# A change to a kernel

A Trainium2 kernel in raw Bass. Each change is traced through the code before it is run; then its result is given, and at the end why.

## The inputs

From the reference program:

~~~python
D_MODEL = 1024
BATCH = 1
SEQ = 256
DEPTH = 1
A_HEADS = 8
A_HEAD_DIM = 64
A_WIDTH = A_HEADS * A_HEAD_DIM
DILATED_PATTERNS = ((128, 1), (512, 4), (2048, 16))
BAND_BLOCK = 128
B_HEADS = 4
QK_NOPE_DIM = 128
QK_ROPE_DIM = 64
QK_HEAD_DIM = QK_NOPE_DIM + QK_ROPE_DIM
V_HEAD_DIM = 128
Q_LORA_RANK = 256
KV_LORA_RANK = 256
B_WIDTH = B_HEADS * V_HEAD_DIM
ROPE_THETA = 10000.0
Q_BLOCK = 128
MIX_WIDTH = A_WIDTH + B_WIDTH
IN_PROJ_WIDTH = 3 * A_WIDTH + Q_LORA_RANK + KV_LORA_RANK + QK_ROPE_DIM
NUM_BUCKETS = 32
MAX_DISTANCE = 2048
N_EXPERTS = 32
TOP_K = 4
D_FF = D_MODEL
SWIGLU_LIMIT = 7.0
SWIGLU_ALPHA = 1.702
EXPERT_BLOCK = 256
RMS_EPS = 1e-6
kernel_name = 'hybrid_dilated_mla_moe_block'
_drawn_inputs = setup_inputs
def setup_inputs(seed: int = 0) -> dict:
    key = jax.random.key(seed)
    ks = jax.random.split(key, 20)
    f32 = jnp.float32
    def nrm(k, shape, scale):
        return jax.random.normal(k, shape, f32) * scale
    def gain(k, shape):
        return 1.0 + 0.02 * jax.random.normal(k, shape, f32)
    L = DEPTH
    return {
        'x': nrm(ks[0], (BATCH, SEQ, D_MODEL), 1.0),
        'attn_norm_g': gain(ks[1], (L, D_MODEL)),
        'w_in': nrm(ks[2], (L, D_MODEL, IN_PROJ_WIDTH), D_MODEL ** -0.5),
        'a_q_norm_g': gain(ks[3], (L, A_HEAD_DIM)),
        'a_k_norm_g': gain(ks[4], (L, A_HEAD_DIM)),
        'rel_bias': nrm(ks[5], (NUM_BUCKETS, A_HEADS), 0.5),
        'q_a_norm_g': gain(ks[6], (L, Q_LORA_RANK)),
        'w_q_b': nrm(ks[7], (L, Q_LORA_RANK, B_HEADS * QK_HEAD_DIM), Q_LORA_RANK ** -0.5),
        'kv_a_norm_g': gain(ks[8], (L, KV_LORA_RANK)),
        'w_kv_b': nrm(ks[9], (L, KV_LORA_RANK, B_HEADS * (QK_NOPE_DIM + V_HEAD_DIM)), KV_LORA_RANK ** -0.5),
        'b_q_norm_g': gain(ks[10], (L, QK_HEAD_DIM)),
        'b_k_norm_g': gain(ks[11], (L, QK_HEAD_DIM)),
        'w_out': nrm(ks[12], (L, MIX_WIDTH, D_MODEL), MIX_WIDTH ** -0.5),
        'ffn_norm_g': gain(ks[13], (L, D_MODEL)),
        'router_w': nrm(ks[14], (L, D_MODEL, N_EXPERTS), D_MODEL ** -0.5),
        'router_b': nrm(ks[15], (L, N_EXPERTS), 0.01),
        'w_gate_up': nrm(ks[16], (L, N_EXPERTS, D_MODEL, 2 * D_FF), D_MODEL ** -0.5),
        'b_gate_up': nrm(ks[17], (L, N_EXPERTS, 2 * D_FF), 0.02),
        'w_down': nrm(ks[18], (L, N_EXPERTS, D_FF, D_MODEL), D_FF ** -0.5),
        'b_down': nrm(ks[19], (L, N_EXPERTS, D_MODEL), 0.02),
    }
def setup_inputs(seed=0):
    import zlib
    import numpy as np
    out = dict(_drawn_inputs(seed))
    spreads = {}
    factors = {'attn_norm_g': 3.108,
     'a_q_norm_g': 2.935,
     'a_k_norm_g': 6.662,
     'q_a_norm_g': 4.427,
     'b_q_norm_g': 3.984,
     'b_k_norm_g': 4.424,
     'b_gate_up': 5.194,
     'b_down': 21.341,
     'kv_a_norm_g': 3.209,
     'ffn_norm_g': 2.863,
     'router_b': 10.185}
    for name, (base, spread) in spreads.items():
        noise = np.random.default_rng([zlib.crc32(name.encode()), seed]).standard_normal(out[name].shape)
        drawn = base * np.exp(spread * noise) if base else spread * noise
        out[name] = jnp.asarray(drawn.astype(out[name].dtype))
    for name, factor in factors.items():
        out[name] = (out[name] * factor).astype(out[name].dtype)
    return out
~~~

## The kernel

This version passes the check below. Parts that the changes do not touch are left out, as marked.

~~~python
from contextlib import ExitStack
import numpy as np
import concourse.bass as bass
from concourse import mybir
F32 = mybir.dt.float32
BF16 = mybir.dt.bfloat16
I32 = mybir.dt.int32
ALU = mybir.AluOpType
ACT = mybir.ActivationFunctionType
AX = mybir.AxisListType.X
P = 128
SEQ, D = 256, 1024
TT = SEQ // P
KD = D // P
HALF = 512
# ... lines 16 to 25 left out
BUCKETS, MAX_DIST = 32, 2048
NEG = -1e30
LOW = -3e38
SLOT = 64
# ... lines 30 to 35 left out
def constants():
    eye = np.eye(P, dtype=np.float32)
    iota = np.tile(np.arange(1, 65, dtype=np.float32), (P, 1))
    before = np.triu(np.ones((P, P), np.float32), 1)
# ... lines 40 to 43 left out
    ang = np.arange(SEQ, dtype=np.float32)[:, None] * inv[None, :]
# ... lines 45 to 51 left out
    d = P + np.arange(P)[:, None] - np.arange(SEQ)[None, :]
    df = np.maximum(d, 1).astype(np.float32)
    half = BUCKETS // 2
    log_b = half + (np.log(df / half) / np.float32(np.log(MAX_DIST / half)) * half).astype(np.int32)
    bucket = np.where(d < half, np.maximum(d, 0), np.minimum(log_b, BUCKETS - 1))
# ... lines 57 to 61 left out
class Steps:
    def __init__(self, sem, names):
        self.sem, self.names, self.next = sem, list(names), 0
# ... lines 65 to 67 left out
    def done(self, name, instruction):
        assert self.names[self.next] == name, (self.names[self.next], name)
        self.next += 1
        instruction.then_inc(self.sem, 1)
def laid_out(v, bucket):
# ... lines 73 to 84 left out
    return {
# ... lines 86 to 92 left out
        "rel_bias": v["rel_bias"][bucket].transpose(0, 2, 1).reshape(P, A_HEADS * SEQ),
        "w_q_b": by_partition(v["w_q_b"][0]),
        "w_kv_b": by_partition(v["w_kv_b"][0]),
        "w_out0": by_partition(w_out[:, 0:HALF]),
        "w_out1": by_partition(w_out[:, HALF:D]),
        "router_w": by_partition(v["router_w"][0]),
        "w_gate_up": v["w_gate_up"][0],
        "b_gate_up": v["b_gate_up"][0].reshape(EXPERTS, 2, P, 2, 4).transpose(1, 3, 0, 2, 4).reshape(P, HALF),
# ... lines 101 to 103 left out
def layer_kernel(nc, x, x_t, vectors, rope_gains, w_ck_rows, w_q_rows, w_v_rows, rel_bias, w_q_b, w_kv_b, w_out0, w_out1, router_w,
                 w_gate_up, b_gate_up, w_down, b_down, c_all, c_count, out):
    with ExitStack() as ctx:
        def sb(name, shape, dt=F32):
            return ctx.enter_context(nc.sbuf_tensor(name, shape, dt))
        def sem(name):
            return ctx.enter_context(nc.semaphore(name))
        ring = sb("ring", [P, 2 * KD * 2 * FF])
        dring = sb("dring", [P, 2 * KD * D])
        GU = [ring[:, b * KD * 2 * FF:(b + 1) * KD * 2 * FF].rearrange("p (k n) -> p k n", k=KD) for b in range(2)]
        DN = [dring[:, b * KD * D:(b + 1) * KD * D].rearrange("p (k n) -> p k n", k=KD) for b in range(2)]
        late = dring[:, KD * D:]
        xs = late[:, 4096:6144].rearrange("p (t n) -> p t n", t=TT)
        hn = sb("hn", [P, TT, D])
        work = sb("work", [P, 4352])
        ident = sb("ident", [P, P])[:, :]
        iota = sb("iota", [P, 64])[:, :]
        eye3 = sb("eye3", [P, EXPERTS])[:, :]
        b_gu = sb("b_gu", [P, HALF])[:, :]
        st = sb("st", [P, 128])
        rt = sb("rt", [P, 192])
        vecs = sb("vecs", [P, 64])
        gains, ffn_gain_pk, router_bias = vecs[:, 0:24], vecs[:, 24:32], vecs[:, 32:64]
        onehot = sb("onehot", [P, 2, SLOT])
        minus_half = sb("minus_half", [P, 1])
        slot_e = sb("slot_e", [1, SLOTS], I32)
        turns = sb("turns", [1, 2], I32)
        w0 = 0
        def wcut(n):
            nonlocal w0
            w0 += n
            return work[:, w0 - n:w0]
        GT, y_flat, xe_flat, sel_flat, selG_flat, hT, gu_flat = (wcut(n) for n in (256, 1024, 1024, 256, 256, 512, 1024))
        assert w0 == 4352
        y_sb = y_flat.rearrange("p (h n) -> p h n", h=2)
# ... lines 139 to 144 stand in the diff
        rope_flat = work[:, 2304:2816]
        rs0 = rope_flat[:, 0:256].rearrange("p (h r) -> p h r", h=B_HEADS)
        rs1 = rope_flat[:, 256:512].rearrange("p (h r) -> p h r", h=B_HEADS)
        hT_last = xe_flat[:, 0:512]
        w_router = hT[:, 0:256].rearrange("p (k e) -> p k e", k=KD)
        k_rot = hT[:, 256:384].rearrange("p (t r) -> p t r", t=TT)
        rope_g = hT[:, 384:512]
        gq_rope, gk_rope = hT[:, 384:448], hT[:, 448:512]
        causal = gu_flat[:, 0:256]
        cos2 = gu_flat[:, 256:384].rearrange("p (t r) -> p t r", t=TT)
        sin2 = gu_flat[:, 384:512].rearrange("p (t r) -> p t r", t=TT)
        before, ones = gu_flat[:, 640:768], gu_flat[:, 768:896]
        row_id, expert_id = gu_flat[:, 896:897], gu_flat[:, 897:897 + EXPERTS]
        GROUPS = 4
        GROUP = KD * 2 * FF // GROUPS
        def chunks_of(g, chunks=NCHUNK, groups=GROUPS):
            return range(g * chunks // groups, (g + 1) * chunks // groups)
        def group(t, g):
            return t[:, g * GROUP:(g + 1) * GROUP].rearrange("p (k n) -> p k n", k=KD)
        w_v, w_q = (group(ring, g) for g in range(2))
        CE_HALF = CE_W // 2
        w_ck = ring[:, 2 * GROUP:2 * GROUP + KD * CK_W].rearrange("p (k n) -> p k n", k=KD)
        w_out_sb = [group(dring, g) for g in range(2)]
        T = ring[:, KD * 2 * FF:]
        t0 = 0
        def tcut(n):
# ... lines 171 to 174 left out
        qTa = tcut(4 * SEQ).rearrange("p (h t) -> p h t", h=4)
        kTa = tcut(4 * SEQ).rearrange("p (h t) -> p h t", h=4)
        qTn = tcut(4 * SEQ).rearrange("p (h t) -> p h t", h=4)
        kTn = tcut(4 * SEQ).rearrange("p (h t) -> p h t", h=4)
        qTr = tcut(4 * SEQ)[:, 0:2 * SEQ].rearrange("p (h t) -> p h t", h=2)
        kTr = tcut(4 * SEQ)[:, 0:2 * SEQ].rearrange("p (h t) -> p h t", h=2)
        bias_a = tcut(A_HEADS * SEQ).rearrange("p (h t) -> p h t", h=A_HEADS)
# ... lines 182 to 186 left out
        counts = T[:, 512:512 + SEQ]
        x_in = T[:, 1024:1024 + KD + KD * SEQ]
# ... lines 189 to 241 left out
        PAIR = 2 * SLOT
        FINE = 3
        y_out = ring[:, 0:2 * D].rearrange("p (t n) -> p t n", t=TT)
        bank = [ctx.enter_context(nc.psum_tensor(f"bank{i}", [P, HALF], F32)) for i in range(8)]
# ... lines 246 to 258 left out
        place_of = {(t, h): (n, j) for n, (t, hs) in heads_of.items() for j, h in enumerate(hs)}
# ... lines 260 to 267 left out
        ps_gate, ps_up, ps_a, ps_b = (bank[(len(jobs) + n) % 8] for n in range(4, 8))
        jobs += [(n, "dve", n if n[:4] != "rank" else f"posr{n[4]}") for n in tail]
        tail_done = ("oP00", "oP10", "hT00", "oP01", "hT10", "hT01", "oP11a", "lg0", "oP11b", "rank0", "oP11", "hT11", "lg1", "rank1")
        job_at = {n: i for i, (n, _, _) in enumerate(jobs)}
        def bank_of(name):
            return bank[bank_at[job_at[name]]]
        gate_of, up_of, down_of = (ps_gate, ps_a), (ps_up, ps_b), (ps_up, ps_a)
        y_acc = [[bank_of(f"oP{t}{h}") for h in range(2)] for t in range(TT)]
        pe_steps, dve_steps, act_steps, pool_steps = sem("pe_steps"), sem("dve_steps"), sem("act_steps"), sem("pool_steps")
        def first_home(k):
            ps, k0 = (ps_gate, 0) if k < 2 else (ps_a, 2) if k < 6 else (ps_b, 6)
            return ps, (k - k0) * PAIR
# ... lines 280 to 290 left out
        DVE = Steps(dve_steps,
                    ["busy"] + [f"xg{k}" for k in range(KD)] + ["rx0", "rx1", "ga", "gb", "rc0", "cT0", "rc1", "cT1"]
                    + [f"{n}{t}" for t in range(2) for n in ("sumq", "rq", "sumk", "addk", "rk", "sumA", "rAq", "rAk", "nscale", "kpe", "kscale")]
                    + [f"{n}{t}" for t in range(2) for n in ("tnq", "taq")]
                    + [f"s0h{h}" for h in range(0, 4)] + ["max00"] + [f"s0h{h}" for h in range(4, 8)] + ["max01"]
                    + [f"s0h{h}" for h in range(8, 12)] + ["max02"]
# ... lines 297 to 301 left out
                    + [f"{n}0" for n in ("max8_", "top", "nm1_", "rep", "mask")]
                    + ["posr0", "sel00", "oP11", "hT11", "r21", "x_zero2", "lg1"]
                    + [f"{n}1" for n in ("max8_", "top", "nm1_", "rep", "mask")]
                    + ["posr1", "sel01", "y_seed11", "cnt", "x1", "x2", "x3"]
                    + [f"{n}{t}" for t in range(2) for n in ("gm", "gden", "grd", "gate")]
                    + ["cum", "td", "tge", "tlt", "tA", "tR", "tE"]
                    + ["table", "pairsum", "turns_fetch", "turns_less",
                       "slots_e", "main_e", "first_m", "first"])
        POOL = Steps(pool_steps,
                     ["half", "px0", "px1", "bias"]
                     + [f"{n}{t}" for t in range(2) for n in ("pc", "gk", "kc", "ks1", "ks2", "kadd")]
                     + [f"{n}{t}" for t in range(2) for n in ("gq", "qc", "qs1", "qs2", "qadd", "pq", "pk", "pa")]
                     + ["n00", "n01", "n02", "n10", "n11", "zero_G", "p20", "p21", "zero_y"])
        ld = {n: sem("ld_" + n) for n in ("xt0", "xt1", "xt4", "x0", "x1", "vecs", "rope_g", "ident", "const", "late", "wCE0", "wCK0", "wCK1", "wCK2", "wCK3", "wCK4",
                                          "wCK6", "wQ", "wV", "lora", "bias", "router", "wout0", "wout1", "b_gu", "b_dn")}
        st_out = sem("st_out")
        gu_loaded = [[sem(f"gu_loaded{b}{c}") for c in range(NCHUNK)] for b in range(2)]
        dn_loaded = [sem(f"dn_loaded{b}") for b in range(2)]
        gu_last = [[sem(f"gu_last{b}{c}") for c in range(NCHUNK)] for b in range(2)]
        gu_used, dn_used = sem("gu_used"), sem("dn_used")
        select_steps, sel_ready, onehot_ready = sem("select_steps"), sem("sel_ready"), sem("onehot_ready")
        xet_done, xet_ready = sem("xet_done"), sem("xet_ready")
        xet_first_done, xet_first_ready = sem("xet_first_done"), sem("xet_first_ready")
        gu_first, gu_half = sem("gu_first"), sem("gu_half")
        gt_done, gt_ready = sem("gt_done"), sem("gt_ready")
        gate_ready, up_ready, upgate_ready = sem("gate_ready"), sem("up_ready"), sem("upgate_ready")
# ... lines 328 to 334 stand in the diff
        def fill(t, c, n=1):
            return t[:, c * (KD // NCHUNK):(c + n) * (KD // NCHUNK), :]
        def gu_dram(e, c, n=1):
            w = w_gate_up[e] if isinstance(e, int) else w_gate_up[bass.ds(e, 1)].rearrange("a d f -> (a d) f")
            return w.rearrange("(p k) f -> p k f", k=KD)[:, c * (KD // NCHUNK):(c + n) * (KD // NCHUNK), :]
        def dn_whole(e):
            w = w_down[e] if isinstance(e, int) else w_down[bass.ds(e, 1)].rearrange("a d f -> (a d) f")
            return w.rearrange("(p k) f -> p k f", p=P)
        def dn_dram(e, c):
            return dn_whole(e)[:, c * (KD // DCHUNK):(c + 1) * (KD // DCHUNK), :]
        def dn_fill(b, c):
            return DN[b][:, c * (KD // DCHUNK):(c + 1) * (KD // DCHUNK), :]
        SLABS = ((0, 1), (1, 1), (2, 1), (3, 1), (4, 2), (6, 2))
        block = ctx.enter_context(nc.Block())
        @block.sync
        def _(sp):
            ck_rows = w_ck_rows.rearrange("(k p) n -> p k n", p=P)
            def load_x(k, n):
                at = KD + k * SEQ if k else 0
                sp.dma_start(x_in[:, at:KD + (k + n) * SEQ], x_t[:, at:KD + (k + n) * SEQ]).then_inc(ld[f"xt{k}"], 16)
            def load_slab(k, n):
                sp.dma_start(w_ck[:, k:k + n, :], ck_rows[:, k:k + n, :]).then_inc(ld[f"wCK{k}"], 16)
            load_x(0, 1)
            sp.dma_start(w_ck[:, 0, 0:CE_W], ck_rows[:, 0, 0:CE_W]).then_inc(ld["wCE0"], 16)
            sp.dma_start(w_ck[:, 0, CE_W:CK_W], ck_rows[:, 0, CE_W:CK_W]).then_inc(ld["wCK0"], 16)
            load_x(1, 3)
# ... lines 361 to 366 left out
            sp.dma_start(ident, c_all[:, 0:P]).then_inc(ld["ident"], 16)
# ... lines 368 to 378 left out
            for g, w in enumerate((w_out0, w_out1)):
# ... lines 380 to 446 left out
                    sp.dma_start(dn_fill(1, c), dn_dram(5, c)).then_inc(dn_loaded[1], 16)
            def fetch(i):
                e = [expert(i * 2 + (b + 2)) for b in range(2)]
                for b in range(2):
                    for c in range(0, NCHUNK, 2):
                        sp.wait_ge(gu_used, i * (2 * NCHUNK) + (b * NCHUNK + c + 2))
                        sp.dma_start(fill(GU[b], c, 2), gu_dram(e[b], c, 2)).then_inc(gu_loaded[b][c], 16)
                for b in range(2):
                    sp.wait_ge(dn_used, i * (2 * DCHUNK) + (b + 1) * DCHUNK)
                    sp.dma_start(DN[b], dn_whole(e[b])).then_inc(dn_loaded[b], 16)
            def fetch_last(i):
                e = [expert(i * 2 + (b + 2)) for b in range(2)]
                for b in range(2):
                    for c in range(NCHUNK):
                        sp.wait_ge(gu_used, i * (2 * NCHUNK) + (b * NCHUNK + c + 1))
                        sp.dma_start(fill(GU[b], c), gu_dram(e[b], c)).then_inc(gu_last[b][c], 16)
                for n, (b, r, rows) in enumerate(LAST_DOWN):
                    c, k = r // 4, r % 4
                    if k == 0:
                        sp.wait_ge(dn_used, i * (2 * DCHUNK) + b * DCHUNK + c + 1)
                    sp.dma_start(dn_fill(b, c)[:, k:k + rows, :], dn_dram(e[b], c)[:, k:k + rows, :]).then_inc(dn_last_loaded[n], 16)
            fetch_first()
            sp.wait_ge(dve_steps, DVE.at("turns_less"))
            turns_fetch = sp.value_load(turns[0:1, 1:2], min_val=EXPERTS // 2 - 2, max_val=(EXPERTS + MAX_MORE) // 2 - 2)
            sp.wait_ge(dve_steps, DVE.at("main_e"))
            fetch_second()
# ... lines 473 to 480 stand in the diff
            sp.wait_ge(st_out, 16 * 2 * TT)
        @block.tensor
        def _(pe):
            def begin(name):
                n = job_at[name]
                last_here = [m for m in range(n) if bank_at[m] == bank_at[n]][-1:]
                for m in last_here:
                    _, engine, step = jobs[m]
                    if engine == "dve":
                        pe.wait_ge(dve_steps, DVE.at(step))
                    else:
                        pe.wait_ge(act_steps, ACTS.at(step))
                return bank_of(name)
            def keep_busy(columns):
                nc.tensor.matmul(bank[7][:, 0:columns], zeros[:, 0:P], zeros[:, 0:columns], start=True, stop=True)
            pe.wait_ge(dve_steps, DVE.at("busy"))
            keep_busy(HALF)
            keep_busy(3 * P)
            def project(name, t, w, n):
                b = begin(name)
                for k in range(KD):
                    last = nc.tensor.matmul(b[:, 0:n], xT[:, k, t * P:(t + 1) * P], w[:, k, :], start=k == 0, stop=k == KD - 1)
                PE.done(name, last)
            def latent(t):
                pe.wait_ge(dve_steps, DVE.at(f"cT{t}"))
# ... lines 506 to 523 left out
            def turn_latent(t):
                b = begin(f"cT{t}")
                pe.wait_ge(act_steps, ACTS.at(f"pE{t}"))
                for j in range(4):
                    last = nc.tensor.transpose(b[:, j * P:(j + 1) * P], pr[:, t, C_COL + j * P:C_COL + (j + 1) * P], ident)
# ... lines 529 to 535 left out
            for k0, n in SLABS[2:]:
                slab(1, k0, n, banks)
                if k0 == 4:
                    pe.wait_ge(ld["ident"], 16)
# ... lines 540 to 549 left out
            def turn(name, blocks):
                b = begin(name)
                for j, src in enumerate(blocks):
                    last = nc.tensor.transpose(b[:, j * P:(j + 1) * P], src, ident)
# ... lines 554 to 565 left out
            def scores(t, even, odd):
# ... lines 567 to 571 left out
                for pair in zip(*(heads_of[n][1] for n in (even, odd))):
                    outs = [banks[place_of[t, h][0]][:, place_of[t, h][1] * nk:(place_of[t, h][1] + 1) * nk] for h in pair]
                    if pair[0] < A_HEADS:
                        for n, h, o in zip((even, odd), pair, outs):
                            r = slice(64 * (h % 2), 64 * (h % 2) + 64)
                            last[n] = nc.tensor.matmul(o, qTa[r, h // 2, t * P:(t + 1) * P], kTa[r, h // 2, 0:nk], start=True, stop=True)
                    else:
                        for h, o in zip(pair, outs):
                            nc.tensor.matmul(o, qTn[:, h - A_HEADS, t * P:(t + 1) * P], kTn[:, h - A_HEADS, 0:nk], start=True, stop=False)
                        for n, h, o in zip((even, odd), pair, outs):
                            g = h - A_HEADS
                            r = slice(64 * (g % 2), 64 * (g % 2) + 64)
# ... lines 584 to 674 left out
            def gather(blocks):
                for k in blocks:
                    o = (ps_a if k < KD // 2 else ps_b)[:, (k % 4) * PAIR:(k % 4 + 1) * PAIR]
# ... lines 678 to 680 left out
            def gather_first(blocks, t):
                for k in blocks:
                    ps, at = first_home(k)
                    last = nc.tensor.matmul(ps[:, at:at + PAIR], hn[:, t, k * P:(k + 1) * P], sel[:, t, :], start=False, stop=t == TT - 1,
                                            skip_group_check=True)
# ... lines 686 to 697 left out
            nc.tensor.matmul(ps_gate[:, 2 * PAIR:4 * PAIR], ident, hn[:, 0, 0:SEQ], start=False, stop=True, skip_group_check=True)
# ... lines 699 to 702 left out
            def scatter():
                for t in range(TT):
                    for h in range(2):
                        nc.tensor.matmul(y_acc[t][h][:, :], GT[:, t * P:(t + 1) * P], y_sb[:, h, :],
                                         start=False, stop=False, skip_group_check=True)
            def add_bias(b):
                for u, ps in enumerate((gate_of[b], up_of[b])):
                    for h in range(2):
                        rows = slice((2 * u + h) * EXPERTS, (2 * u + h + 1) * EXPERTS)
                        nc.tensor.matmul(ps[64 * h:64 * h + 64, :], onehot[rows, b, :], b_gu[rows, :], start=False, stop=False,
# ... lines 713 to 715 left out
            def gate_up_rows(b, rows):
                for k in rows:
                    for u, ps in enumerate((gate_of[b], up_of[b])):
                        for h in range(2):
                            last = nc.tensor.matmul(ps[64 * h:64 * h + 64, :], xeT[:, k, b * SLOT:(b + 1) * SLOT],
# ... lines 721 to 745 left out
            def turn_hidden(n):
                pe.wait_ge(h_ready, n + 1)
                for c in range(4):
                    last = nc.tensor.transpose(ps_gate[:, c * P:(c + 1) * P], g_sb[:, c * P:(c + 1) * P], ident)
                last.then_inc(t_done, 1)
            def place_rows(i):
                pe.wait_ge(sel_ready, i * 2 + 1)
                pe.wait_ge(up_ready, i * 2 + 2)
                for t in range(TT):
                    last = nc.tensor.transpose(ps_b[:, t * P:(t + 1) * P], selG[:, t, :], ident)
                last.then_inc(gt_done, 1)
            def down(b):
                for c in range(DCHUNK):
                    for k in range(4):
                        o = k * P + c * SLOT
                        for h in range(2):
                            last = nc.tensor.matmul(down_of[b][64 * h:64 * h + 64, :], hT[:, o:o + SLOT], DN[b][:, c * 4 + k, h * HALF:(h + 1) * HALF],
                                                    start=c == 0 and k == 0, stop=c == DCHUNK - 1 and k == 3)
                    last.then_inc(dn_used, 1)
            def down_both(i, dn_counts):
# ... lines 766 to 769 left out
                pe.wait_ge(gt_ready, i + 1)
                pe.wait_ge(sel_ready, i * 2 + 2)
# ... lines 772 to 778 left out
            def first_pair():
# ... lines 780 to 795 left out
                for t in range(TT):
                    last = nc.tensor.transpose(gate_ps[:, t * P:(t + 1) * P], gate[:, t, :], ident)
# ... lines 798 to 810 left out
                place_rows(0)
                down_both(0, (64, 80))
            def pair_of_experts(i):
                gate_up(i, 0, range(0, 2))
                pe.wait_ge(onehot_ready, i * 2 + 1)
                add_bias(0)
                gate_up(i, 0, range(2, 4))
                pe.wait_ge(y_ready, i * 2 + 1)
                gate_up(i, 1, range(0, 2))
                pe.wait_ge(onehot_ready, i * 2 + 2)
                add_bias(1)
                turn_hidden(i * 2)
                gate_up(i, 1, range(2, 4))
                scatter()
                place_rows(i)
                down_both(i, (96, 112) if isinstance(i, int) else ((i + 5) * 16, (i + 7) * 16))
            cnt_ps, cum_ps, table_ps = ps_b[0:EXPERTS, 0:1], ps_b[0:EXPERTS, 8:9], ps_b[:, 64:64 + 3 * MORE]
            gate_ps = ps_a[0:EXPERTS, 0:SEQ]
            pe.wait_ge(ld["b_gu"], 16)
            def last_pair(i):
                gate_up_last(i, 0, range(0, 2))
                pe.wait_ge(onehot_ready, i * 2 + 1)
                add_bias(0)
                gate_up_last(i, 0, range(2, 4))
                pe.wait_ge(y_ready, i * 2 + 1)
                scatter()
                gate_up_last(i, 1, range(0, 2))
                pe.wait_ge(onehot_ready, i * 2 + 2)
                add_bias(1)
                turn_hidden(i * 2)
                gate_up_last(i, 1, range(2, 4))
# ... lines 842 to 852 stand in the diff
                    for n, (piece_b, piece_r, _) in enumerate(LAST_DOWN):
                        if (piece_b, piece_r) == (b, r):
                            pe.wait_ge(dn_last_loaded[n], 16)
                    o = k * P + c * SLOT
                    for h in range(2):
                        last = nc.tensor.matmul(ps[64 * h:64 * h + 64, :], h_sb[:, o:o + SLOT], DN[b][:, r, h * HALF:(h + 1) * HALF],
                                                start=r == 0, stop=r == KD - 1)
                if rows[-1] == KD - 1:
                    last.then_inc(dn_last, 1)
            first_pair()
            pe.wait_ge(gu_half, 16 * NCHUNK)
            pe.wait_ge(dve_steps, DVE.at("turns_less"))
            turns_less = pe.value_load(turns[0:1, 0:1], min_val=EXPERTS // 2 - 1, max_val=(EXPERTS + MAX_MORE) // 2 - 1)
            pair_of_experts(1)
# ... lines 867 to 881 stand in the diff
                act.wait_ge(act_steps, ACTS.at(name))
            def square_x(t):
                act.wait_ge(ld[f"x{t}"], 16)
                ACTS.done(f"sqx{t}", nc.scalar.activation(sq[:, 0:D], xs[:, t, :], ACT.Square, scale=float(D) ** -0.5, accum_out=r_x[:, t:t + 1]))
                own(f"sqx{t}")
            def scaled(name, o, n, r):
                act.wait_ge(pe_steps, PE.at(name))
                ACTS.done(name, nc.scalar.activation(o, bank_of(name)[:, 0:n], ACT.Copy, scale=r))
            def first_parts(t):
                act.wait_ge(pool_steps, POOL.at(f"px{t}"))
                scaled(f"pC{t}", pr[:, t, C_COL:C_COL + CE_HALF], CE_HALF, r_x[:, t:t + 1])
                scaled(f"pE{t}", pr[:, t, C_COL + CE_HALF:IN_W], CE_HALF, r_x[:, t:t + 1])
                scaled(f"pK{t}", pr[:, t, 512:1024], 512, r_x[:, t:t + 1])
            def square_latent(t):
                own(f"pE{t}")
                for g, n in ((0, "sqc"), (1, "sqc_b")):
                    ACTS.done(f"{n}{t}", nc.scalar.activation(sq[:, 0:LORA], pr[:, t, C_COL + g * LORA:C_COL + (g + 1) * LORA], ACT.Square,
                                                              scale=float(LORA) ** -0.5, accum_out=r_c[:, t, g:g + 1]))
                    own(f"{n}{t}")
                ACTS.done(f"sqe{t}", nc.scalar.activation(sq[:, 0:ROPE], pr[:, t, KPE_COL:IN_W], ACT.Square, accum_out=s_kpe[:, t:t + 1]))
                own(f"sqe{t}")
            square_x(0)
            act.dma_start(rope_g, rope_gains[:, :]).then_inc(ld["rope_g"], 16)
            act.dma_start(counts, c_count[:, :]).then_inc(ld["bias"], 16)
            act.dma_start(bias_a, rel_bias.rearrange("p (h t) -> p h t", h=A_HEADS)).then_inc(ld["bias"], 16)
            act.dma_start(w_router, router_w.rearrange("p (k e) -> p k e", k=KD)).then_inc(ld["router"], 16)
# ... lines 908 to 932 left out
            def copied(name, o, i):
                act.wait_ge(pe_steps, PE.at(name))
                ACTS.done(name, nc.scalar.activation(o, i, ACT.Copy))
            def of(name, blocks=4):
                return bank_of(name)[:, 0:blocks * P].rearrange("p (h t) -> p h t", h=blocks)
            for t in range(TT):
                cols = slice(t * P, (t + 1) * P)
                copied(f"tnk{t}", kTn[:, :, cols], of(f"tnk{t}"))
                copied(f"trq{t}", qTr[:, :, cols], of(f"trq{t}", 2))
                copied(f"trk{t}", kTr[:, :, cols], of(f"trk{t}", 2))
                copied(f"tak{t}", kTa[:, :, cols], of(f"tak{t}"))
# ... lines 944 to 950 left out
            for g in range(3):
                copied(f"P0{g}", probT0[:, g * 512:(g + 1) * 512], bank_of(f"P0{g}")[:, :])
            exponentials(1, range(8, 12))
            scaled("pV1", pr[:, 1, 1024:1536], 512, r_x[:, 1:2])
            copied("vA0", mixT[0][:, 0:4, :], of("vA0"))
            for g in range(0, 6, 2):
                copied(f"P1{g}", probT1[g], bank_of(f"P1{g}")[:, :])
            copied("vA1", mixT[1][:, 0:4, :], of("vA1"))
            def square(t, g):
                act.wait_ge(dve_steps, DVE.at(f"oP{t}{g}"))
                half = slice(g * HALF, (g + 1) * HALF)
                ACTS.done(f"sq2_{t}{g}", nc.scalar.activation(hn[:, t, half], xs[:, t, half], ACT.Square, scale=float(D) ** -0.5,
                                                              accum_out=ss_2[:, t, g:g + 1]))
            def normalise(t):
                own(f"sq2_{t}1")
                act.wait_ge(pool_steps, POOL.at(f"p2{t}"))
                ACTS.done(f"hn{t}", nc.scalar.activation(hn[:, t, :].rearrange("p (k q) -> p k q", k=KD), xs[:, t, :].rearrange("p (q k) -> p k q", k=KD),
                                                         ACT.Copy, scale=r_2[:, t:t + 1]))
# ... lines 969 to 983 left out
            nc.scalar.activation(GT[0:EXPERTS, :], ps_a[0:EXPERTS, 0:SEQ], ACT.Copy).then_inc(y_ready, 1)
            def sigmoid(b, n):
                act.wait_ge(gate_ready, n + 1)
                nc.scalar.activation(gate_of[b][:, :], g_sb, ACT.Sigmoid, scale=ALPHA).then_inc(sig_ready, 1)
            def turned_hidden(n, o):
                act.wait_ge(t_done, n + 1)
                nc.scalar.activation(o, ps_gate[:, :], ACT.Copy).then_inc(hT_ready, 1)
            def rows_placed(i):
                act.wait_ge(gt_done, i + 1)
                nc.scalar.activation(GT, ps_b[:, 0:SEQ], ACT.Copy).then_inc(gt_ready, 1)
            def expert_rows(b, n):
                act.wait_ge(dn_used, (n + 1) * DCHUNK)
                for h in range(2):
                    last = nc.scalar.activation(y_sb[64 * b:64 * b + 64, h, :], down_of[b][64 * h:64 * h + 64, :], ACT.Copy)
                last.then_inc(y_ready, 1)
            def pair_of_experts(i):
                sigmoid(0, i * 2)
                turned_hidden(i * 2, hT)
                sigmoid(1, i * 2 + 1)
                rows_placed(i)
                expert_rows(0, i * 2)
                turned_hidden(i * 2 + 1, hT)
                expert_rows(1, i * 2 + 1)
            def last_pair(i):
                sigmoid(0, i * 2)
# ... lines 1009 to 1023 stand in the diff
            turns_less = act.value_load(turns[0:1, 0:1], min_val=EXPERTS // 2 - 1, max_val=(EXPERTS + MAX_MORE) // 2 - 1)
            with act.Fori(1, turns_less) as i:
                pair_of_experts(i)
            last_pair(turns_less)
        @block.vector
        def _(dve):
            V = nc.vector
            def own(name):
                dve.wait_ge(dve_steps, DVE.at(name))
            def ps(name, rows=P):
                dve.wait_ge(pe_steps, PE.at(name))
                return bank_of(name)[0:rows, :]
            def mean(name, r, add, times):
                DVE.done(name, V.tensor_scalar(r, r, add, times, ALU.add, ALU.mult))
            def with_gain(name, o, at, n=4):
                src = ps(name)[:, 0:512].rearrange("p (k t) -> p k t", k=4)
                g = gains[:, at:at + 4].unsqueeze(2).to_broadcast([P, 4, P])
                DVE.done(name, V.tensor_tensor(o, src, g, ALU.mult))
            DVE.done("busy", V.memset(zeros, 0.0))
            for k in range(KD):
                if k in (0, 1, 4):
                    dve.wait_ge(ld[f"xt{k}"], 16)
                DVE.done(f"xg{k}", V.tensor_scalar(xT[:, k, :], x_raw[:, k, :], x_in[:, k:k + 1], None, ALU.mult))
            def mean_x(t):
                dve.wait_ge(act_steps, ACTS.at(f"sqx{t}"))
# ... lines 1049 to 1089 left out
            for t in range(TT):
                cols = slice(t * P, (t + 1) * P)
                DVE.done(f"tnq{t}", V.tensor_scalar(qTn[:, :, cols], ps(f"tnq{t}").rearrange("p (h t) -> p h t", h=4), gain_b, None, ALU.mult))
                DVE.done(f"taq{t}", V.tensor_scalar(qTa[:, :, cols], ps(f"taq{t}").rearrange("p (h t) -> p h t", h=4), gain_a, None, ALU.mult))
            dve.wait_ge(ld["const"], 16)
            def masked(t, m):
                nk = (t + 1) * P
                for h in range(4 * m, 4 * m + 4):
                    n, j = place_of[t, h]
                    r = r_a[:, t, h:h + 1] if h < 8 else r_q[:, t, h - 8:h - 7]
                    add = bias_a[:, h, SEQ - nk:SEQ] if h < 8 else causal[:, SEQ - nk:SEQ]
                    DVE.done(f"s{t}h{h}", V.scalar_tensor_tensor(prob[t][:, h, :], ps(n)[:, j * nk:(j + 1) * nk], r, add, ALU.mult, ALU.add))
# ... lines 1102 to 1106 left out
            def weighted(g):
                p = prob[1][:, 2 * g:2 * g + 2, :]
                DVE.done(f"n1{g}", V.tensor_tensor(p, p, den[:, 1, 2 * g:2 * g + 2].unsqueeze(2).to_broadcast([P, 2, SEQ]), ALU.mult))
            def mixed(t):
                DVE.done(f"vB{t}", V.tensor_copy(mixT[t][:, 4:8, :], ps(f"vB{t}").rearrange("p (h t) -> p h t", h=4)))
# ... lines 1112 to 1127 left out
            for g in range(1, 6, 2):
                DVE.done(f"P1{g}", V.tensor_copy(probT1[g], ps(f"P1{g}")))
            mixed(1)
            def residual(t, g):
                part = xs[:, t, g * HALF:(g + 1) * HALF]
                DVE.done(f"oP{t}{g}", V.tensor_tensor(part, ps(f"oP{t}{g}"), part, ALU.add))
            def seed(t, g):
                own(f"oP{t}{g}")
                DVE.done(f"y_seed{t}{g}", V.tensor_copy(y_acc[t][g][:, :], xs[:, t, g * HALF:(g + 1) * HALF]))
# ... lines 1137 to 1141 left out
            def logits(t):
                src = ps(f"lg{t}")
# ... lines 1144 to 1156 left out
            def take_tokens():
                for k0, ps, n in ((0, ps_a, 1), (4, ps_b, 2)):
                    yield n
                    V.tensor_tensor(xeT[:, k0:k0 + 4, :], ps[:, :].rearrange("p (k j) -> p k j", k=4),
                                    ffn_gain_pk[:, k0:k0 + 4].unsqueeze(2).to_broadcast([P, 4, PAIR]), ALU.mult).then_inc(xet_ready, 1)
            def place(t):
                src = ps(f"rank{t}")
                DVE.done(f"posr{t}", V.scalar_tensor_tensor(pos[:, t, :], src[:, 0:EXPERTS], 1.0, mask[:, t, :], ALU.add, ALU.mult))
                own(f"posr{t}")
                for b in range(2):
                    last = V.tensor_scalar(sel[:, t, b * SLOT:(b + 1) * SLOT], iota, pos[:, t, b:b + 1], None, ALU.is_equal)
# ... lines 1168 to 1179 left out
            for n, b in enumerate((ps_a, ps_b)):
# ... lines 1181 to 1198 left out
            def first_tokens(k0, n, done):
                ps, o = first_home(k0)
                V.tensor_tensor(xeT[:, k0:k0 + n, :], ps[:, o:o + n * PAIR].rearrange("p (k j) -> p k j", k=n),
# ... lines 1202 to 1210 left out
            DVE.done("cnt", V.tensor_copy(cnt[0:E], ps_b[0:E, 0:1]))
            own("cnt")
            DVE.done("x1", V.tensor_scalar(extra[0:E], cnt[0:E], float(SLOT), None, ALU.is_gt))
            own("x1")
            DVE.done("x2", V.scalar_tensor_tensor(extra[0:E], cnt[0:E], 2.0 * SLOT, extra[0:E], ALU.is_gt, ALU.add))
            own("x2")
            DVE.done("x3", V.scalar_tensor_tensor(extra[0:E], cnt[0:E], 3.0 * SLOT, extra[0:E], ALU.is_gt, ALU.add))
# ... lines 1218 to 1227 left out
            DVE.done("cum", V.tensor_copy(cum[0:E], ps_b[0:E, 8:9]))
# ... lines 1229 to 1238 left out
            for t in range(TT):
                for b in range(2):
                    last = V.tensor_scalar(selG[:, t, b * SLOT:(b + 1) * SLOT], iota, pos[:, t, b:b + 1], gate[:, t, b:b + 1],
                                           ALU.is_equal, ALU.mult)
            last.then_inc(sel_ready, 1)
            dve.wait_ge(pe_steps, PE.at("table"))
            DVE.done("table", V.tensor_copy(table, ps_b[:, 64:64 + 3 * MORE]))
# ... lines 1246 to 1252 left out
            DVE.done("first_m", V.tensor_scalar(slot_first[:, EXPERTS:SLOTS], table[:, 0:MORE], -8.0 * SLOT, 8.0 * SLOT, ALU.mult, ALU.add))
            own("first_m")
            DVE.done("first", V.scalar_tensor_tensor(slot_first[:, EXPERTS:SLOTS], table[:, MORE:2 * MORE], float(SLOT), slot_first[:, EXPERTS:SLOTS], ALU.mult, ALU.add))
            def select():
                for t in range(TT):
                    for b in range(2):
                        last = V.tensor_scalar(sel[:, t, b * SLOT:(b + 1) * SLOT], iota, rel_pos[b][:, t:t + 1], None, ALU.is_equal)
                last.then_inc(sel_ready, 1)
                for t in range(TT):
                    for b in range(2):
                        last = V.tensor_scalar(selG[:, t, b * SLOT:(b + 1) * SLOT], iota, rel_pos[b][:, t:t + 1], slot_gate[b][:, t:t + 1],
                                               ALU.is_equal, ALU.mult)
                last.then_inc(sel_ready, 1)
            def hidden(b, n):
                dve.wait_ge(gu_used, (n + 1) * NCHUNK)
                V.tensor_scalar(g_sb, gate_of[b][:, :], LIMIT, None, ALU.min).then_inc(gate_ready, 1)
                V.tensor_scalar(u_sb, up_of[b][:, :], LIMIT, -LIMIT, ALU.min, ALU.max).then_inc(up_ready, 1)
                dve.wait_ge(gate_ready, n + 1)
                dve.wait_ge(up_ready, n + 1)
                V.scalar_tensor_tensor(u_sb, u_sb, 1.0, g_sb, ALU.add, ALU.mult).then_inc(upgate_ready, 1)
                dve.wait_ge(upgate_ready, n + 1)
                dve.wait_ge(sig_ready, n + 1)
                V.tensor_tensor(g_sb.rearrange("p (c q) -> p c q", c=4), gate_of[b][:, :].rearrange("p (q c) -> p c q", c=4),
                                u_sb.rearrange("p (q c) -> p c q", c=4), ALU.mult).then_inc(h_ready, 1)
            def pair_of_experts(i):
                for b in range(2):
                    hidden(b, i * 2 + b)
                dve.wait_ge(select_steps, (i + 1) * SEL_OPS)
                dve.wait_ge(gt_done, i + 1)
                select()
                for m in take_tokens():
                    dve.wait_ge(xet_done, (i + 1) * 2 + m)
            own("first")
            pair_of_experts(0)
            turns_less = dve.value_load(turns[0:1, 0:1], min_val=EXPERTS // 2 - 1, max_val=(EXPERTS + MAX_MORE) // 2 - 1)
            with dve.Fori(1, turns_less) as i:
# ... lines 1289 to 1300 stand in the diff
        @block.gpsimd
        def _(pool):
            G = nc.gpsimd
            def own(name):
                pool.wait_ge(pool_steps, POOL.at(name))
            def rotate(kind, t, o, scratch, cos, sin):
                POOL.done(f"{kind}c{t}", G.tensor_tensor(scratch[0], o, cos, ALU.mult))
                POOL.done(f"{kind}s1{t}", G.tensor_tensor(scratch[1][..., 0:32], o[..., 32:64], sin[..., 0:32], ALU.mult))
                POOL.done(f"{kind}s2{t}", G.tensor_tensor(scratch[1][..., 32:64], o[..., 0:32], sin[..., 32:64], ALU.mult))
                own(f"{kind}s2{t}")
                return G.tensor_tensor(o, scratch[0], scratch[1], ALU.add)
            def root(name, r, n, made):
                pool.wait_ge(dve_steps, DVE.at(made))
                POOL.done(name, G.tensor_tensor(r, r, minus_half[:, :].to_broadcast([P, n]), ALU.pow))
            POOL.done("half", G.memset(minus_half[:, :], -0.5))
            own("half")
            for t in range(TT):
                root(f"px{t}", r_x[:, t:t + 1], 1, f"rx{t}")
            pool.wait_ge(ld["bias"], 32)
            POOL.done("bias", G.tensor_tensor(bias_a, bias_a, counts.unsqueeze(1).to_broadcast([P, A_HEADS, SEQ]), ALU.add))
            pool.wait_ge(ld["const"], 16)
            pool.wait_ge(ld["rope_g"], 16)
            for t in range(TT):
                root(f"pc{t}", r_c[:, t, :], 2, f"rc{t}")
                k = k_rot[:, t, :]
                pool.wait_ge(act_steps, ACTS.at(f"pE{t}"))
# ... lines 1327 to 1344 left out
            for b in range(2):
                G.tensor_copy(onehot[:, b, :], eye3[:, b:b + 1].to_broadcast([P, SLOT])).then_inc(onehot_ready, 1)
# ... lines 1347 to 1351 left out
            for g in range(2):
                weighted(f"n1{g}", prob[1][:, 2 * g:2 * g + 2, :], den[:, 1, 2 * g:2 * g + 2], [P, 2, SEQ], "rden10")
            pool.wait_ge(pe_steps, PE.at("vB1"))
            POOL.done("zero_G", G.memset(GT, 0.0))
# ... lines 1356 to 1369 left out
            def pair_of_experts(i):
                for b in range(2):
                    select(b, i * 2 + (b + 2))
                for b in range(2):
                    e = slot_expert(i * 2 + (b + 2))
                    pool.wait_ge(gu_used, i * (2 * NCHUNK) + (b + 1) * NCHUNK)
                    G.tensor_copy(onehot[:, b, :], eye3[:, bass.ds(e, 1)].to_broadcast([P, SLOT])).then_inc(onehot_ready, 1)
# ... lines 1377 to 1379 left out
            with pool.Fori(1, turns_less) as i:
                pool.wait_ge(sel_ready, i * 2 + 1)
# ... lines 1382 to 1384 left out
def kernel(**inputs):
# ... lines 1386 to 1397 left out
    args.append(nc.dram_tensor("out_0_dram", (1, SEQ, D), _mybir.dt.float32, kind="ExternalOutput").ap())
# ... lines 1399 to 1401 left out
~~~

## The check

Each version is built for the chip and then run in the instruction-level simulator with its race detector on. The run must end, and the outputs must be finite and agree with the reference within bounds. A version can fail by a data race, a semaphore race, a deadlock, NaN or inf, wrong values, a read of memory that it has not written, or a refusal by the build. The simulator fills memory that was never written with NaN and refuses most reads of bytes that still belong to an earlier tile. The race detector takes semaphore waits and drains, with what follows from them, as order. Queue order serves between TensorE's matmuls and transposes, except in the row-tile case below; on another engine it does not order a compute instruction's write after an earlier compute instruction's read, whatever the distance. It also counts as data races, when nothing orders them, two engines on one PSUM bank and 32-partition quadrant, reads included; two matmuls from different row tiles of one tiling mode into one bank and quadrant; and two Pool instructions in which different Q7 cores both read or both write the same 16 partitions, the cores being counted from each operand's start partition. A wait on an engine's compute instruction covers its earlier compute instructions. Most reads of SBUF or PSUM bytes last written under another tensor's name are refused, padding included.

## Change 1, to the kernel above

~~~diff
--- before.py
+++ after.py
@@ -139,6 +139,8 @@
         xeT = xe_flat.rearrange("p (k j) -> p k j", k=KD)
         sel = sel_flat.rearrange("p (t j) -> p t j", t=TT)
         selG = selG_flat.rearrange("p (t j) -> p t j", t=TT)
+        y_end = [y_sb[:, n, :] for n in range(2)]
+        GT_end = [GT, sel_flat]
         g_sb, u_sb = gu_flat[:, 0:512], gu_flat[:, 512:1024]
         sqw = work[:, 0:1280]
         zeros = y_flat[:, 0:HALF]
@@ -328,7 +330,7 @@
         sig_ready, h_ready = sem("sig_ready"), sem("h_ready")
         t_done, hT_ready = sem("t_done"), sem("hT_ready")
         y_ready, y_final, out_ready = sem("y_ready"), sem("y_final"), sem("out_ready")
-        dn_last, y_last0, y_last1, out_dve = sem("dn_last"), sem("y_last0"), sem("y_last1"), sem("out_dve")
+        dn_last, y_end0, y_end1, out_dve = sem("dn_last"), sem("y_end0"), sem("y_end1"), sem("out_dve")
         LAST_DOWN = tuple((0, r, 2) for r in range(0, KD, 2)) + ((1, 0, 2), (1, 2, 2)) + tuple((1, r, 1) for r in range(4, KD))
         dn_last_loaded = [sem(f"dn_last_loaded{n}") for n in range(len(LAST_DOWN))]
         SEL_OPS = 4
@@ -473,8 +475,8 @@
             with sp.Fori(2, turns_fetch) as i:
                 fetch(i)
             fetch_last(turns_fetch)
-            for h in range(2):
-                for t in range(TT):
+            for t in range(TT):
+                for h in range(2):
                     sp.wait_ge(out_dve if h == 0 else out_ready, t + 1)
                     half = slice(h * HALF, (h + 1) * HALF)
                     sp.dma_start(out[0, t * P:(t + 1) * P, half], y_out[:, t, half]).then_inc(st_out, 16)
@@ -842,11 +844,33 @@
                 pe.wait_ge(hT_ready, i * 2 + 1)
                 down_last(0, range(0, 6), ps_up, hT)
                 turn_hidden(i * 2 + 1)
-                place_rows(i)
+                place_end(i)
                 down_last(0, range(6, 8), ps_up, hT)
                 pe.wait_ge(gt_ready, i + 1)
                 pe.wait_ge(hT_ready, i * 2 + 2)
-                down_last(1, range(0, 8), ps_b, hT_last)
+                down_last(1, range(0, 4), ps_b, hT_last)
+                pe.wait_ge(y_end0, 2)
+                for t in range(TT):
+                    scatter_end(0, t)
+                down_last(1, range(4, 8), ps_b, hT_last)
+                pe.wait_ge(y_end1, 2)
+                for t in range(TT):
+                    scatter_end(1, t).then_inc(y_final, 1)
+            def place_end(i):
+                pe.wait_ge(sel_ready, i * 2 + 1)
+                pe.wait_ge(up_ready, i * 2 + 2)
+                for n in range(2):
+                    for t in range(TT):
+                        at = (n * TT + t) * P
+                        for h in range(2):
+                            last = nc.tensor.matmul(ps_b[64 * h:64 * h + 64, at:at + P], selG[:, t, n * SLOT:(n + 1) * SLOT], ident, start=True, stop=True)
+                last.then_inc(gt_done, 1)
+            def scatter_end(n, t):
+                for h in range(2):
+                    half = slice(64 * h, 64 * h + 64)
+                    last = nc.tensor.matmul(y_acc[t][h][:, :], GT_end[n][half, t * P:(t + 1) * P], y_end[n][half, :],
+                                            start=False, stop=n == 1, skip_group_check=True)
+                return last
             def down_last(b, rows, ps, h_sb):
                 for r in rows:
                     c, k = r // 4, r % 4
@@ -867,15 +891,6 @@
             with pe.Fori(2, turns_less) as i:
                 pair_of_experts(i)
             last_pair(turns_less)
-            for h, copied in ((0, y_last0), (1, y_last1)):
-                for q in range(2):
-                    pe.wait_ge(copied, 2 + q)
-                    cols = slice(q * 256, (q + 1) * 256)
-                    for t in range(TT):
-                        last = nc.tensor.matmul(y_acc[t][h][:, cols], GT[:, t * P:(t + 1) * P], y_sb[:, h, cols],
-                                                start=False, stop=True, skip_group_check=True)
-                        if q == 1:
-                            last.then_inc(y_final, 1)
         @block.scalar
         def _(act):
             def own(name):
@@ -1009,15 +1024,14 @@
                 turned_hidden(i * 2, hT)
                 sigmoid(1, i * 2 + 1)
                 turned_hidden(i * 2 + 1, hT_last)
-                rows_placed(i)
-                act.wait_ge(dn_last, 1)
-                nc.scalar.activation(y_sb[0:64, 0, :], ps_up[0:64, :], ACT.Copy).then_inc(y_last0, 1)
-                act.wait_ge(dn_last, 2)
-                for q in range(2):
-                    cols = slice(q * 256, (q + 1) * 256)
-                    nc.scalar.activation(y_sb[64:128, 0, cols], ps_b[0:64, cols], ACT.Copy).then_inc(y_last0, 1)
+                act.wait_ge(gt_done, i + 1)
+                nc.scalar.activation(GT_end[0], ps_b[:, 0:SEQ], ACT.Copy)
+                nc.scalar.activation(GT_end[1], ps_b[:, SEQ:2 * SEQ], ACT.Copy).then_inc(gt_ready, 1)
+                for n, (ps, copied) in enumerate(((ps_up, y_end0), (ps_b, y_end1))):
+                    act.wait_ge(dn_last, n + 1)
+                    nc.scalar.activation(y_end[n][:, 0:256], ps[:, 0:256], ACT.Copy).then_inc(copied, 1)
                 for t in range(TT):
-                    act.wait_ge(y_final, TT + t + 1)
+                    act.wait_ge(y_final, t + 1)
                     nc.scalar.activation(y_out[:, t, HALF:D], y_acc[t][1][:, :], ACT.Copy).then_inc(out_ready, 1)
             pair_of_experts(0)
             act.wait_ge(dve_steps, DVE.at("turns_less"))
@@ -1289,12 +1303,9 @@
                 pair_of_experts(i)
             for b in range(2):
                 hidden(b, turns_less * 2 + b)
-            dve.wait_ge(dn_last, 1)
-            V.tensor_copy(y_sb[0:64, 1, :], ps_up[64:128, :]).then_inc(y_last1, 1)
-            dve.wait_ge(dn_last, 2)
-            for q in range(2):
-                cols = slice(q * 256, (q + 1) * 256)
-                V.tensor_copy(y_sb[64:128, 1, cols], ps_b[64:128, cols]).then_inc(y_last1, 1)
+            for n, (ps, copied) in enumerate(((ps_up, y_end0), (ps_b, y_end1))):
+                dve.wait_ge(dn_last, n + 1)
+                V.tensor_copy(y_end[n][:, 256:HALF], ps[:, 256:HALF]).then_inc(copied, 1)
             for t in range(TT):
                 dve.wait_ge(y_final, t + 1)
                 V.tensor_copy(y_out[:, t, 0:HALF], y_acc[t][0][:, :]).then_inc(out_dve, 1)
~~~

### Trace

1. Hunks in order.
- Hunk 1: new views `y_end = [y_sb[:, n, :]]` (128 x 512 each) and `GT_end = [GT, sel_flat]` (128 x 256 each).
- Hunk 2: semaphores `y_last0`, `y_last1` renamed `y_end0`, `y_end1`.
- Hunk 3: output DMA loop becomes t outer, h inner; waits on `out_dve`, `out_ready`.
- Hunk 4: PE `last_pair`: `place_end` writes `ps_b` (two partition halves, four 128-column blocks); `down_last(1)` split in two; `scatter_end` writes `y_acc[t][h]`; waits `y_end0`, `y_end1`; increments `gt_done`, `y_final`.
- Hunk 5: the final PE scatter loop goes, with its waits on `y_last0/1` and four `y_final` increments.
- Hunk 6: ScalarE copies `ps_b` into `GT_end[0]`, `GT_end[1]`; copies `ps[:, 0:256]` into `y_end[n]`; waits `y_final` t + 1.
- Hunk 7: VectorE copies `ps[:, 256:HALF]` into `y_end[n]`.

2. Hunk 3. ScalarE increments `out_ready` once per t and VectorE increments `out_dve` once per t. The four waits are `out_dve` 1, `out_ready` 1, `out_dve` 2, `out_ready` 2. Each is met by a single engine, and `st_out` still reaches 16 * 2 * 2 = 64.

3. `place_end`, shapes. `selG[:, t, n*64:(n+1)*64]` is the stationary operand, K = 128, M = 64; `ident` is 128 x 128; the output is 64 partitions x 128 columns at partition 0 or 64, in PSUM. `at` runs 0, 128, 256, 384, ending at 512, one bank. The result is slot j of expert n against token (t, p), duplicated on both halves. Does a later `start=True` spoil an earlier block? The Trainium skill (PSUM — Partial Sum Buffer) states that the first-matmul flag clears written-bits and not data, and nothing accumulates here, so the four blocks survive. All eight matmuls use rows 0 to 127, so no row tiles differ.

4. Is `ps_b` free for `place_end`? `ps_b` is `up_of[1]`; its reader is `V.tensor_scalar(u_sb, up_of[b][:, :], ...).then_inc(up_ready, 1)` over all 512 columns, and `pe.wait_ge(up_ready, i * 2 + 2)` covers it. For i = 15 that is 32, the increment of `hidden(1, 31)`. The wait `sel_ready, i * 2 + 1` is copied from `place_rows`; `select()` increments twice, and the initial `selG` block once more. The `sel` increment of `place` is on lines left out, so the count cannot be formed in full; with one increment for pair 0 and two per `select()`, value 2i + 1 is the `selG` increment of the i-th `select()`, which fits.

5. ScalarE copy into `GT_end[0]` and `GT_end[1]`. `act.wait_ge(gt_done, i + 1)` orders the reads of `ps_b`. `GT` was last read by `scatter()` on PE, and `sel` by the gather matmuls on PE, both earlier in the PE stream than `place_end`, so the wait on its last matmul covers them. The last VectorE write of `sel` precedes the `selG` increment that PE waited for. `sel_flat` is a slice of `work`, the same tensor name. The increment of `gt_ready` sits on the second copy and covers the first; `pe.wait_ge(gt_ready, i + 1)` then lets `down_last(1)` overwrite `ps_b`. Closed by those two waits.

6. `down_last` split. `start=r == 0`, `stop=r == KD - 1`; `dn_last` increments only when `rows[-1] == 7`: once after `range(6, 8)` for b = 0, once after `range(4, 8)` for b = 1. `range(0, 4)` gives none. Totals 1 and 2 match the waits. `scatter_end(0, t)` between the halves writes `y_acc` banks with `start=False`, leaving the open group in `ps_b` alone.

7. The evacuation of `ps_up` and `ps_b`. Before the change ScalarE read `ps_up[0:64, :]` and VectorE read `ps_up[64:128, :]`: one bank, quadrants 0 to 1 against 2 to 3. After it:
- ScalarE: `act.wait_ge(dn_last, n + 1)`, then `activation(y_end[n][:, 0:256], ps[:, 0:256], ACT.Copy)`.
- VectorE: `dve.wait_ge(dn_last, n + 1)`, then `V.tensor_copy(y_end[n][:, 256:HALF], ps[:, 256:HALF])`.
Each `bank` is `[P, HALF]` fp32, 2 KiB per partition, one bank. For n = 0 both engines read `ps_up` on partitions 0 to 127, all four quadrants, at different columns.

8. Does any wait order the two reads? ScalarE's waits before its read are `gate_ready`, `t_done`, `gt_done`, `dn_last`. The latest VectorE event reaching it is the last `hidden`, through `h_ready` and `t_done`; the VectorE copy comes after that. VectorE's waits are those in `hidden` (`sig_ready` at 2i + 2 is ScalarE's second sigmoid, earlier than the copy) and `dn_last`. Both copies increment `y_end0`, which only PE waits on. Neither read is ordered after the other. The check counts two engines on one bank and quadrant as a data race, reads included, and the Trainium skill (PSUM — Partial Sum Buffer) states that disjoint columns of the same bank and quadrant still collide. This is a data race at n = 0, and again at n = 1 on `ps_b`.

9. `y_end0` and `y_end1` each receive one increment from ScalarE and one from VectorE; PE waits for 2, the total, so only both together meet it. No semaphore race there. The writes into `y_sb` follow the read by `scatter()` through `dn_last`.

10. `scatter_end`. For h = 0 the operands start at partition 0, for h = 1 at partition 64, K = 64, M = 128, N = 512. `y_end[n][64h:64h+64, :]` holds output half h of expert n, and `GT_end[n]` has the same rows on both halves, so the values fit. Row tiles: within one t the two matmuls go to different banks. Across calls, `y_acc[t][h]` always gets row tile h, so two tiles of this mode never share a bank. The earlier full-row `scatter()` into the same banks is another tiling mode, and the waits on `y_end0` (through `dn_last`) cover it.

11. Removed loop and `y_final`. It now counts 2; both readers wait t + 1. The increment sits on the h = 1 matmul; the Trainium skill (TensorE: Matmul & The Clock Gate) states that matmuls complete in program order, so h = 0 is covered. ScalarE reads `y_acc[t][1]`, VectorE `y_acc[t][0]`; the bank assignment is on lines left out, and these are separate accumulators by name. No wait is left unmet: `y_end0` depends on `dn_last` 1, issued before PE waits on it.

12. Weighing. Operands in steps 3 and 10 sit in legal memories and start partitions, so no refusal is expected from the printed lines. No deadlock or value fault was found. The unordered ScalarE and VectorE reads of `ps_up` in step 8 occur on every schedule, right after `dn_last` reaches 1. The run is expected to fail there with a data race, a PSUM bank conflict.

Verdict before the run: it fails with a data race (chance of passing: 3 in 100).

### Result

The version failed with a data race.

~~~text
PsumBankConflict: PSUM bank conflict (core 0): Activation READ(bank4) and the earlier DVE READ(bank4) both use PSUM bank 4, partitions 0-31, and nothing orders them: the earlier instruction is DVE instruction #437 and engine Activation is only synchronized with DVE instructions through #436.
Prior Instruction I-2350 : DVE TensorCopy wait:S[dn_last]>=1 out=[dt.float32@work_set+512:[[4352, 128], [1, 256]]] in=[dt.float32@bank4_set+256:[[512, 128], [1, 256]]]  update:S[y_end0]++1
Current Instruction I-1920 : ACT Activation wait:S[dn_last]>=1 out=[dt.float32@work_set+256:[[4352, 128], [1, 256]]] in=[dt.float32@bank4_set:[[512, 128], [1, 256]], 0, 1, 0] func=ActivationFunctionType.Copy  update:S[y_end0]++1
~~~

## Trying a fix

Steps 7 and 8 found it: `bank4` is `ps_up` at n = 0, DVE #437 reads from column 256, Activation from column 0, both after `dn_last` 1, and Activation knows DVE only through #436. The engines need disjoint quadrants; splitting partitions instead of columns supplies them, for `ps_b` too.

~~~diff
--- before.py
+++ after.py
@@ -1030,5 +1030,5 @@
                 for n, (ps, copied) in enumerate(((ps_up, y_end0), (ps_b, y_end1))):
                     act.wait_ge(dn_last, n + 1)
-                    nc.scalar.activation(y_end[n][:, 0:256], ps[:, 0:256], ACT.Copy).then_inc(copied, 1)
+                    nc.scalar.activation(y_end[n][0:64, :], ps[0:64, :], ACT.Copy).then_inc(copied, 1)
                 for t in range(TT):
                     act.wait_ge(y_final, t + 1)
@@ -1306,5 +1306,5 @@
             for n, (ps, copied) in enumerate(((ps_up, y_end0), (ps_b, y_end1))):
                 dve.wait_ge(dn_last, n + 1)
-                V.tensor_copy(y_end[n][:, 256:HALF], ps[:, 256:HALF]).then_inc(copied, 1)
+                V.tensor_copy(y_end[n][64:128, :], ps[64:128, :]).then_inc(copied, 1)
             for t in range(TT):
                 dve.wait_ge(y_final, t + 1)
~~~

ScalarE now reads quadrants 0 and 1 of each bank and VectorE quadrants 2 and 3, so their unordered reads no longer share a quadrant. Together they still fill all 128 partitions and 512 columns of `y_end[n]`, and the counts of 2 stay. No space is added. What remains is a fault hidden behind the first, in the row-tiled `scatter_end` or the reuse of `sel_flat`; the printed waits appear to cover both. Chance of passing: 88 in 100.

The patched version passed the check.

The run confirms that the partition split removes the reported conflict, and the check finds no other fault in the patched version; the patched version was not run on a chip. The patch cures the fault and adds no wait: the two copies stay unordered on disjoint quadrants. It gives up only the column split, keeping `place_end`, `scatter_end` and the counts of 2. The split for `ps_b` was never tested alone.

## Why change 1 failed

The deciding rule comes from the Trainium skill (PSUM — Partial Sum Buffer): two engines on one bank and quadrant collide, reads and disjoint columns included, while different quadrants of one bank run clean. The kernel before the change was protected by its partition split, `ps_up[0:64, :]` against `ps_up[64:128, :]`.

By that page a chip would be harmed whenever the two reads overlap: an error status and mostly wrong read data (not run).

The trace in hindsight. The forecast of the trace was right, and steps 7 and 8 decided it. The second conflict of step 8, on `ps_b` at n = 1, was not reached in the failing run; the patched version removes it by the same partition split. Step 4 rested on left-out lines for the `sel_ready` count, and step 11 for the banks of `y_acc`; the patched version passed with both unchanged. The results show that the build accepted the new operands of steps 3 and 10.

To carry over. When a change divides the evacuation of one PSUM bank between ScalarE and VectorE, check the partition ranges of the two reads: a split by columns leaves both on the same quadrants and needs a wait between them, while a split by 32-partition quadrants does not.
